# A change to a kernel

A Trainium2 kernel in Tile. Each change is traced through the code before it is run; then its result is given, and at the end why.

## The inputs

From the reference program:

~~~python
D_MODEL = 1024
BATCH = 1
SEQ = 1024
DEPTH = 2
CHUNK = 64
Q_BLOCK = 128
CONV_K = 4
EPS = 1e-6
GLA_HEADS = 4
GLA_DK = 64
GLA_DV = 128
GLA_QK = GLA_HEADS * GLA_DK
GLA_WIDTH = GLA_HEADS * GLA_DV
GLA_GATE_RANK = 16
GLA_GATE_TEMP = 16.0
DIFF_HEADS = 4
DIFF_DH = 64
DIFF_DV = 2 * DIFF_DH
DIFF_QK = DIFF_HEADS * 2 * DIFF_DH
DIFF_WIDTH = DIFF_HEADS * DIFF_DV
MIX_WIDTH = GLA_WIDTH + DIFF_WIDTH
GLA_CONV_WIDTH = 2 * GLA_QK + GLA_WIDTH
SPLIT_SIZES = (GLA_QK, GLA_QK, GLA_WIDTH, GLA_GATE_RANK, GLA_WIDTH,
               DIFF_QK, DIFF_QK, DIFF_WIDTH, DIFF_WIDTH)
IN_WIDTH = 2 * GLA_QK + 2 * GLA_WIDTH + GLA_GATE_RANK + 2 * DIFF_QK + 2 * DIFF_WIDTH
DEPTH_2 = 1
MLA_HEADS = 8
MLA_Q_LORA = 256
MLA_KV_LORA = 128
MLA_NOPE_DIM = 64
MLA_ROPE_DIM = 32
MLA_V_DIM = 64
ROPE_THETA = 10000.0
SC_DIM = 256
SC_WIDTH = 3
SSD_HEADS = 4
SSD_HEAD_DIM = 64
SSD_GROUPS = 2
SSD_STATE = 128
SSD_CONV_WIDTH = 4
SSD_CHUNK = 128
FFN_DIM = 2816
FFN_CONV_WIDTH = 3
NORM_EPS = 1e-6
def setup_inputs(seed=0):
    out = dict(first_inputs(seed))
    for name, value in second_inputs(seed + 1).items():
        if name != "x":
            out[name + "_2"] = value
    return out
def setup_inputs(seed=0):
    import zlib
    import numpy as np
    out = dict(_drawn_inputs(seed))
    spreads = {}
    factors = {'norm_g': 5.982,
     'b_gk': 8.0,
     'gla_norm_g': 8.0,
     'qn_g': 8.0,
     'kn_g': 8.0,
     'lam_q1': 5.635,
     'lam_k1': 4.347,
     'lam_q2': 4.485,
     'lam_k2': 5.793,
     'diff_norm_g': 8.0,
     'norm_mix_post_2': 28.408,
     'norm_ffn_pre_2': 20.184,
     'norm_ffn_post_2': 40.248,
     'mla_q_norm_2': 8.0,
     'mla_kv_norm_2': 8.0,
     'ssd_conv_b_2': 25.193,
     'ssd_d_2': 62.608,
     'ssd_norm_2': 37.64,
     'ffn_conv_b_2': 19.897,
     'ssd_dt_bias_2': 8.0,
     'ssd_a_log_2': 5.022}
    for name, (base, spread) in spreads.items():
        noise = np.random.default_rng([zlib.crc32(name.encode()), seed]).standard_normal(out[name].shape)
        drawn = base * np.exp(spread * noise) if base else spread * noise
        out[name] = __import__('jax').numpy.asarray(drawn.astype(out[name].dtype))
    for name, factor in factors.items():
        out[name] = (out[name] * factor).astype(out[name].dtype)
    return out
~~~

## The kernel

This version passes the check below. Parts that the changes do not touch are left out, as marked.

~~~python
import math
from contextlib import ExitStack
import numpy as np
import concourse.bass as bass
import concourse.tile as tile
from concourse import mybir
from concourse.masks import make_identity
F32 = mybir.dt.float32
F32R = mybir.dt.float32r
BF16 = mybir.dt.bfloat16
I32 = mybir.dt.int32
AF = mybir.ActivationFunctionType
ALU = mybir.AluOpType
AX = mybir.AxisListType
PSUM = bass.MemoryType.PSUM
DRAM = bass.MemoryType.DRAM
P = 128
D = 1024
S = 1024
KT = D // P
HALF = 512
NF = 22
WR = 2
EPS = 1e-6
NEG = -1.0e30
MAGIC = float(0x5F3759DF)
PI_SAFE = 3.1415925
def _vec_index():
    off, idx = 0, {}
    def put(name, n):
        nonlocal off
        idx[name] = off
        off += n
# ... lines 34 to 60 left out
VIDX, NVEC = _vec_index()
def build(ctx, tc, io, out, upto=99, dbg=None):
    nc = tc.nc
    V, A, T, G = nc.vector, nc.scalar, nc.tensor, nc.gpsimd
    const = ctx.enter_context(tc.tile_pool(name="const", bufs=1))
    wpool = ctx.enter_context(tc.tile_pool(name="wpool", bufs=2))
    small = ctx.enter_context(tc.tile_pool(name="small", bufs=4))
    dpool = ctx.enter_context(tc.tile_pool(name="dpool", bufs=1, space=DRAM))
    vec = const.tile([P, NVEC], F32, name="vec")
    nc.sync.dma_start(vec, io["vec"])
    def col(name, i=0, p0=0, p1=P):
        j = VIDX[name] + i
        return vec[p0:p1, j:j + 1]
    def col_block(name):
        return vec[:, VIDX[name]:VIDX[name] + KT]
    ident = const.tile([P, P], F32, name="ident")
    make_identity(nc, ident)
    ident_b = const.tile([P, P], BF16, name="ident_b")
    V.tensor_copy(ident_b, ident)
    ones_d = const.tile([P, P], F32, name="ones_d")
    G.memset(ones_d, 1.0 / D)
    ones_h = const.tile([P, P], F32, name="ones_h")
    G.memset(ones_h, 1.0 / 128)
    bones = const.tile([P, P], F32R, name="bones")
# ... lines 85 to 87 left out
    sel = const.tile([P, 4, P], F32, name="sel")
    for j in range(4):
        V.tensor_copy(sel[:, j, :].rearrange("p (g c) -> p g c", c=32), ident[:, 32 * j:32 * j + 32].unsqueeze(1).to_broadcast([P, 4, 32]))
    half = const.tile([P, P], BF16, name="half")
    G.memset(half, 0.0)
    G.memset(half[0:64, 64:128], NEG)
    tri = const.tile([P, P], BF16, name="tri")
    G.memset(tri, 0.0)
    G.affine_select(out=tri, in_=tri, compare_op=ALU.is_ge, fill=NEG, base=0, pattern=[[-1, P]], channel_multiplier=1)
    trit = const.tile([P, P], BF16, name="trit")
    G.memset(trit, 0.0)
    G.affine_select(out=trit, in_=trit, compare_op=ALU.is_ge, fill=NEG, base=0, pattern=[[1, P]], channel_multiplier=-1)
    def rows(shape=(P, S), dt=F32):
        return dpool.tile(list(shape), dt)
    def transpose(dst, src):
        n = src.shape[0]
        T.transpose(dst, src, ident[:n, :n])
    def load_w(src, kt, m=P, pool=None, tag="w", bufs=3, tiles=None):
        hi, lo = tiles or ((pool or wpool).tile([P, kt, m], F32R, tag=tag + e, name="w" + e, bufs=bufs) for e in "hl")
        n = kt * m
        fh, fl = (t.rearrange("p k m -> p (k m)") for t in (hi, lo))
        for a in range(0, n, HALF):
            b = min(n, a + HALF)
            raw = wpool.tile([P, HALF], F32, tag="wr", name="wr", bufs=WR)[:, :b - a]
            nc.sync.dma_start(raw, src[:, a:b])
            with tc.high_priority(offset=150):
                A.activation(fh[:, a:b], raw, AF.Copy)
                V.tensor_tensor(fl[:, a:b], raw, fh[:, a:b].bitcast(F32), ALU.subtract)
        return hi, lo
    def mm3(ps, w, r, start, stop):
        (wh, wl), (rh, rl) = w, r
        T.matmul(ps, wh, rh, start=start, stop=False)
        T.matmul(ps, wh, rl, start=False, stop=False)
        T.matmul(ps, wl, rh, start=False, stop=stop)
    def split(hi, lo, src):
        A.activation(hi, src, AF.Copy)
        V.tensor_tensor(lo, src, hi.bitcast(F32), ALU.subtract)
    def rstd_y(pss, dsts, y, eps=None):
        b = pss[0].shape[1] // 32
        n = b * len(pss)
        x, t = (small.tile([P, 64], F32, tag=f"nw{i}", name=f"nw{i}", bufs=2)[:, :n] for i in range(2))
        for i, (ps, d) in enumerate(zip(pss, dsts)):
# ... lines 130 to 136 left out
        for _ in range(3):
# ... lines 138 to 140 left out
    def spread(dst, y):
        V.transpose(out=dst, in_=y.unsqueeze(2).to_broadcast([P, y.shape[1], 32]))
    def rstd(pss, dsts, eps=None):
        b = pss[0].shape[1] // 32
        y = small.tile([P, 64], F32, tag="nw2", name="nw2", bufs=2)[:, :b * len(pss)]
        rstd_y(pss, dsts, y, eps)
        for i, d in enumerate(dsts):
            spread(d, y[:, i * b:(i + 1) * b])
    def softmax_rows(bank, dst, nk, passes, mask, sums):
        scs = []
        mx = small.tile([P, 2], F32, tag="mx", name="mx")
# ... lines 152 to 162 left out
        if len(scs) == 2:
            V.tensor_tensor(nb, nb, mx[:, 1:2], ALU.min)
        for i, (sc, n0, n1) in enumerate(scs):
            A.activation(dst[:, n0:n1], sc[:, :n1 - n0], AF.Exp, bias=nb, accum_out=sums[:, i:i + 1])
    def hsl(hf):
        return slice(hf * HALF, (hf + 1) * HALF)
    HT, hpool = [], []
    for hf in range(2):
        hpool.insert(0, ExitStack())
        hp = hpool[0].enter_context(tc.tile_pool(name=f"H{hf}", bufs=1, side="right"))
        HT.insert(0, [hp.tile([P, KT, HALF], F32R, name=f"H{e}{hf}") for e in "hl"])
    def hk(k, c0, c1):
        hf, o = divmod(c0, HALF)
        return tuple(t[:, k, o:o + c1 - c0] for t in HT[hf])
    def gemm_cols(ps, w, c0, c1, m=P):
        hi, lo = w
        for k in range(KT):
            mm3(ps, (hi[:, k, :m], lo[:, k, :m]), hk(k, c0, c1), k == 0, k == KT - 1)
# ... lines 181 to 183 left out
    def norm_split(t, xm, k, c0, c1, r, gcol, shift=None):
        V.scalar_tensor_tensor(t, xm, gcol(k), r, ALU.mult, ALU.mult)
        hi, lo = hk(k, c0, c1)
        if shift is None:
            split(hi, lo, t)
        else:
            A.activation(hi, t, AF.Identity, bias=shift(k))
            V.scalar_tensor_tensor(lo, t, shift(k), hi.bitcast(F32), ALU.add, ALU.subtract)
    mods = [[const.tile([P, KT], F32, name=f"mod{l}{p}") for p in range(3)] for l in range(2)]
    g1s = [const.tile([P, KT], F32, name=f"g1_{l}") for l in range(2)]
    PRE = (2, 4, 5)
    pre = {}
    pres = ExitStack()
    with ExitStack() as es:
        prep = pres.enter_context(tc.tile_pool(name="prep", bufs=1, space=PSUM, reuse_waits="tile"))
        pool = es.enter_context(tc.tile_pool(name="init", bufs=1))
        xt = [pool.tile([P, S], F32, name=f"x{k}") for k in range(KT)]
        crow = pool.tile([P, D], F32, name="crow")
        nc.sync.dma_start(crow, io["c"].to_broadcast([P, D]))
        for k in range(KT):
            nc.sync.dma_start(xt[k], io["xT"][k])
        t = pool.tile([P, S], F32, tag="sq0", name="sq0", bufs=2)
        A.activation(t, crow, AF.Tanh, scale=0.5)
        V.scalar_tensor_tensor(crow, t, 1.0, crow, ALU.add, ALU.mult)
        for j in PRE:
            pre[j] = [prep.tile([P, HALF], F32, name=f"pre{j}{hf}") for hf in range(2)]
        pss = pre[PRE[-1]]
        for k in range(KT):
            t = pool.tile([P, S], F32, tag="sq0", name="sq0", bufs=2)
            A.activation(t, xt[k], AF.Square)
            for hf in range(2):
                T.matmul(pss[hf], ones_d, t[:, hsl(hf)], start=k == 0, stop=k == KT - 1)
        rs = [pool.tile([P, HALF], F32, name=f"rs{hf}") for hf in range(2)]
# ... lines 217 to 219 left out
        for k in range(KT):
            acs = []
            for part in range(2):
                wt = pool.tile([P, D], F32, tag="adw", name="adw", bufs=4)
                nc.sync.dma_start(wt, io["w_ada0"][part, k])
                ac = small.tile([P, 1], F32, tag="ac", name="ac")
                V.scalar_tensor_tensor(wt, wt, 0.5, crow, ALU.mult, ALU.mult, accum_out=ac)
# ... lines 227 to 230 left out
            if k == 0:
                for j in PRE:
                    wi[j] = load_w(io["w_in"][0, j], KT, pool=pool, tag="wi", bufs=len(PRE))
            for hf in range(2):
                t = pool.tile([P, HALF], F32, tag="nt", name="nt", bufs=2)
                norm_split(t, xt[k][:, hsl(hf)], k, hf * HALF, (hf + 1) * HALF, rs[hf], lambda k: g1s[0][:, k:k + 1], lambda k: mods[0][0][:, k:k + 1])
            for j in PRE:
                for hf in range(2):
                    mm3(pre[j][hf], (wi[j][0][:, k, :], wi[j][1][:, k, :]), hk(k, hf * HALF, (hf + 1) * HALF), k == 0, k == KT - 1)
    od = dpool.tile([KT, P, S], F32, name="od")
    mixers, mixps = ExitStack(), ExitStack()
    L = mixers.enter_context(tc.tile_pool(name="L", bufs=1, reuse_waits="tile"))
    def wk(dt=F32, shape=(P, S)):
        return L.tile(list(shape), dt, tag="w", name="w", bufs=9)
    def sh(dt=F32, shape=(P, HALF)):
        return L.tile(list(shape), dt, tag="s", name="s", bufs=8)
    def big(tag, dt=F32, shape=(P, S)):
        return L.tile(list(shape), dt, tag=tag, name=tag, bufs={"w": 9, "p": 4, "ev": 2, "z": 2, "ah": 2, "al": 2}.get(tag, 1))
    def long():
        return big("al", F32, (P, HALF))
    preu = {}
    for j in PRE:
        preu[j] = wk()
        for hf in range(2):
            A.activation(preu[j][:, hsl(hf)], pre[j][hf], AF.Copy)
    pres.close()
    pm = mixps.enter_context(tc.tile_pool(name="pm", bufs=1, space=PSUM, reuse_waits="tile"))
    pc = mixps.enter_context(tc.tile_pool(name="pc", bufs=3, space=PSUM, reuse_waits="tile"))
    pt = mixps.enter_context(tc.tile_pool(name="pt", bufs=2, space=PSUM, reuse_waits="tile"))
    px = mixps.enter_context(tc.tile_pool(name="px", bufs=1, space=PSUM, reuse_waits="tile"))
    g.one_mm = False
    turns = {}
    def turn(name, n):
        turns[name] = (turns.get(name, -1) + 1) % n
        return turns[name]
    def mm_tile():
        return pm.tile([P, HALF], F32, tag="mb" if not g.one_mm and turn("mm", 2) else "ma", name="mm")
    def sc_tile():
        if g.one_mm and turn("sc", 4) == 3:
            return pm.tile([P, HALF], F32, tag="mb", name="sc")
        return pc.tile([P, HALF], F32, tag="sc", name="sc")
    def proj_steps(src, dst):
        w = load_w(src, KT)
        for hf in range(2):
            ps = mm_tile()
            gemm_cols(ps, w, hf * HALF, (hf + 1) * HALF)
            A.activation(dst[:, hsl(hf)], ps, AF.Copy)
            yield
    def proj(src, dst):
        for _ in proj_steps(src, dst):
            pass
    def tokens(dst, src, scale=1.0):
        for q in range(2):
            ps = pt.tile([P, 4, P], F32, tag="tp", name="tp")
            for i in range(4):
                transpose(ps[:, i, :], src[:, (4 * q + i) * P:(4 * q + i + 1) * P])
            A.activation(dst[:, 4 * q:4 * q + 4, :], ps, AF.Copy, scale=scale)
    def silu2(z):
        for hf in range(2):
            t, zh = sh(), z[:, hsl(hf)]
            A.activation(t, zh, AF.Tanh, scale=0.5)
            V.scalar_tensor_tensor(zh, t, 1.0, zh, ALU.add, ALU.mult)
    def token_cols(v, n):
        ps = px.tile([P, 4] + list(n), F32, tag="ax", name="tc")
        for j in range(4):
            T.matmul(ps[:, j], sel[:, j, :], v, start=True, stop=True)
        return ps
    def group_rstd(srcs, ones, c0=0, c1=S, eps=None, scale=1.0):
        pss, rs = [], []
        for src in srcs:
            for a in range(c0, c1, HALF):
                n = min(HALF, c1 - a)
                ps = pt.tile([P, HALF], F32, tag="tp", name="ms")[:, :n]
                for i, u in enumerate(src):
                    sq = sh()[:, :n]
                    A.activation(sq, u[:, a:a + n], AF.Square, scale=scale)
# ... lines 307 to 311 left out
                    G.tensor_tensor(lo, sq, hi.bitcast(F32), ALU.subtract)
                    T.matmul(ps, ones, hi, start=True, stop=False)
                    T.matmul(ps, ones, lo, start=False, stop=True)
                pss.append(ps)
        for src in srcs:
# ... lines 317 to 320 left out
    def headnorm(os_, ones, gcol, zs, dsts, c0=0, c1=S, direct=False, eps=None):
        if eps is not None:
            e = small.tile([P, 32], F32, tag="ec", name="ec", bufs=2)[:, :(c1 - c0) // 32]
# ... lines 324 to 326 left out
        for o, z, dst in zip(os_, zs, dsts):
            for a in range(c0, c1, HALF):
# ... lines 329 to 334 left out
                else:
                    nc.sync.dma_start(od[dst][:, a:b], r)
    def load_o(k, c0, c1):
        raw = sh()[:, :c1 - c0]
        nc.sync.dma_start(raw, od[k][:, c0:c1])
        split(*hk(k, c0, c1), raw)
    def sumsq(acc, src, first):
        if first:
            A.activation(acc, src, AF.Square)
        else:
            t = sh()[:, :acc.shape[1]]
            A.activation(t, src, AF.Square)
            V.tensor_tensor(acc, acc, t, ALU.add)
    def col_mean(acc):
        ps = px.tile([P, HALF], F32, tag="ax", name="nps")[:, :acc.shape[1]]
        T.matmul(ps, ones_d, acc, start=True, stop=True)
        return ps
    def slabs(tiles, n):
        return [t[:, a:a + n] for t in tiles for a in range(0, S, n)][:KT]
    cact2 = big("x4")
    nc.sync.dma_start(cact2, io["c"].to_broadcast([P, D]))
    silu2(cact2)
    later = [(0, 2, k) for k in range(KT)] + [(1, p, k) for p in range(3) for k in range(KT)]
    def ada_later(layer):
        if not later or layer == 0 and later[0][:2] == (1, 2):
            return
        l, part, k = later.pop(0)
        ac = small.tile([P, 2], F32, tag="ac2", name="ac")
        for i in range(2):
            wt = sh()
            nc.sync.dma_start(wt, io["w_ada1"][3 * l + part - 2, k, i])
            V.scalar_tensor_tensor(wt, wt, 0.5, cact2[:, hsl(i)], ALU.mult, ALU.mult, accum_out=ac[:, i:i + 1])
        b = VIDX[f"b_ada{l}"] + part * KT + k
        V.scalar_tensor_tensor(mods[l][part][:, k:k + 1], ac[:, 0:1], vec[:, b:b + 1], ac[:, 1:2], ALU.add, ALU.add)
    def layer(l, xsrc, xdst):
        lam_init = 0.8 - 0.6 * math.exp(-0.3 * l)
        win = io["w_in"][l]
        def conv_silu(j, ci):
            u = preu.pop(j, None) if l == 0 else None
            if u is None:
                u = big("p")
                proj(win[j], u)
            acc = wk()
            cw = lambda tap: col(f"conv{l}", tap * 8 + ci)
            A.activation(acc, u, AF.Copy, scale=cw(3))
            for s in (1, 2, 3):
# ... lines 381 to 386 left out
        lp = small.tile([64, 2], F32, tag="lp", name="lp", bufs=1)
        V.tensor_tensor(lp[:, 0:1], vec[0:64, lv:lv + 1], vec[0:64, lv + 1:lv + 2], ALU.mult)
        V.tensor_tensor(lp[:, 1:2], vec[0:64, lv + 2:lv + 3], vec[0:64, lv + 3:lv + 4], ALU.mult)
        lps = px.tile([P, 2], F32, tag="ax", name="ax")
        T.matmul(lps, ones_d[0:64], lp, start=True, stop=True)
        le = small.tile([P, 2], F32, tag="le", name="le", bufs=1)
        A.activation(le, lps, AF.Exp, scale=float(D))
        nlam = const.tile([P, 1], F32, name=f"nlam{l}")
        V.scalar_tensor_tensor(nlam, le[:, 1:2], -lam_init, le[:, 0:1], ALU.add, ALU.subtract)
        dg = const.tile([P, 1], F32, name=f"dg{l}")
        V.tensor_scalar(dg, col(f"diff_g{l}"), 0.5 * (1.0 - lam_init), None, ALU.mult)
        qg = const.tile([P, 1], F32, name=f"qg{l}")
        V.tensor_scalar(qg, col(f"qn{l}"), 0.125, None, ALU.mult)
        kg = col(f"kn{l}")
        gg = const.tile([P, 1], F32, name=f"gg{l}")
        V.tensor_scalar(gg, col(f"gla_g{l}"), 0.5, None, ALU.mult)
        graw = wpool.tile([P, KT, 16], F32, tag="wr", name="wr", bufs=WR)
        nc.sync.dma_start(graw, io["w_glr"][l].rearrange("p (k m) -> p k m", k=KT))
        gw = big("vl", F32R, (P, KT, 32))
        A.activation(gw[:, :, 0:16], graw, AF.Copy)
        V.tensor_tensor(gw[:, :, 16:32], graw, gw[:, :, 0:16].bitcast(F32), ALU.subtract)
        glr = big("vh", F32, (32, S))
        for hf in range(2):
            ps = mm_tile()
            for k in range(KT):
                for i, x in enumerate(hk(k, hf * HALF, (hf + 1) * HALF)):
                    T.matmul(ps[:32], gw[:, k, :], x, start=k == 0 and i == 0, stop=k == KT - 1 and i == 1)
            A.activation(glr[:, hsl(hf)], ps[:32], AF.Copy)
        wgk = long()[0:32, 0:256]
        nc.sync.dma_start(wgk, io["w_gk"][l])
        GQ, GK, GV, GZ, DQ, DK, DV, DZ = 0, 2, 4, 8, 12, 16, 20, 24
        def gla_pair(p):
            mn = wk()
            ab = wk()
            for hf in range(2):
                ps = px.tile([P, HALF], F32, tag="ax", name="ax")
# ... lines 423 to 434 left out
            a = L.tile([P, 16], F32, tag="ga", name="ga", bufs=2)
# ... lines 436 to 439 left out
            V.scalar_tensor_tensor(kc, kc, 0.5, mn, ALU.mult, ALU.mult)
            kt = wk(shape=(P, 8, P))
            tokens(kt, kc)
            vts = []
            for j in range(2):
                vc = conv_silu(GV + 2 * p + j, 4 + 2 * p + j)
                vt = wk(shape=(P, 8, P))
                tokens(vt, vc, 0.5)
                vts.append(vt)
            Ss = [wk(shape=(P, 8, P)), wk(shape=(P, 8, P))]
            prev = None
            for t in range(8):
                for c in range(2):
                    n = 2 * t + c
                    rs = slice(64 * c, 64 * c + 64)
                    ups = px.tile([P, 2, P], F32, tag="ax", name="ax")
                    for j in range(2):
                        T.matmul(ups[:, j, :], kt[rs, t, :], vts[j][rs, t, :], start=True, stop=True)
                    cur = Ss[n // 8][:, n % 8, :]
                    for j in range(2):
                        hs = slice(64 * j, 64 * j + 64)
                        if n == 0:
                            V.tensor_copy(cur[hs], ups[hs, j, :])
                        else:
                            V.scalar_tensor_tensor(cur[hs], prev[hs], a[hs, n:n + 1], ups[hs, j, :], ALU.mult, ALU.add)
                    prev = cur
            qc = conv_silu(GQ + p, p)
            os_ = [wk(), wk()]
            for qt in range(4):
                qb = big("ah", F32, (P, 4, 2, 64))
# ... lines 470 to 474 left out
                ops = px.tile([P, 4, 2, 64], F32, tag="ax", name="ax")
# ... lines 476 to 487 left out
        def diff_prep(h):
            res = Ns()
            res.eps = small.tile([P, 8], F32, tag="el", name="el", bufs=2)
# ... lines 491 to 493 left out
            proj(win[DQ + h], q)
            for i, r in enumerate(group_rstd([[k], [q]], bones)):
                u, c = ((k, kg), (q, qg))[i // 2]
                u = u[:, hsl(i % 2)]
                V.scalar_tensor_tensor(u, u, c, r, ALU.mult, ALU.mult)
            res.k, res.q = [], []
            for a, b in sl:
                t = wk(F32R)
                A.activation(t[a], k[a], AF.Copy)
                V.tensor_tensor(t[b], k[a], t[a].bitcast(F32), ALU.subtract)
                res.k.append(t)
            for hf in range(2):
                hi, lo = wk(F32R), wk(F32R)
                for m, (a, b) in enumerate(sl):
                    A.activation(hi[a, hsl(m)], q[a, hsl(hf)], AF.Copy)
                    nc.gpsimd.dma_start(hi[b, hsl(m)], hi[a, hsl(m)])
# ... lines 510 to 513 left out
            res.vl = big("vl", F32R, (P, 8, P))
            w = load_w(win[DV + h], KT)
            for hf in range(2):
                mm, v = mm_tile(), sh()
                gemm_cols(mm, w, hf * HALF, (hf + 1) * HALF)
                A.activation(v, mm, AF.Copy)
                ps = pt.tile([P, 4, P], F32, tag="tp", name="tp")
# ... lines 521 to 524 left out
        def diff_attn(r, o, sb):
            attn = []
            for i in (2 * sb, 2 * sb + 1):
                nk = (i + 1) * P
                ls = small.tile([P, 2, 2], F32, tag="ls", name="ls")
# ... lines 530 to 538 left out
                cf = small.tile([P, 1], F32, tag="cf", name="cf")
# ... lines 540 to 544 left out
            def mm(kb, c0, ah, al, start, stop):
                mm3(pv[:, c0:], (r.vh[:, kb, :], r.vl[:, kb, :]), (ah, al), start, stop)
# ... lines 547 to 549 left out
        def out_part(c0, c1, xs):
# ... lines 551 to 553 left out
            for m in range(KT):
                w = load_w(io["w_out"][l, m], KT)
                ps = mm_tile()[:, :n]
                gemm_cols(ps, w, c0, c1)
                A.activation(xs[m], ps, AF.Copy, scale=gate[:, m:m + 1])
            for m in range(KT):
                xo = big("ah", F32, (P, HALF))[:, :n]
                nc.sync.dma_start(xo, xsrc[m][:, c0:c1])
                V.tensor_tensor(xs[m], xs[m], xo, ALU.add)
                nc.sync.dma_start(xdst[m][:, c0:c1], xs[m])
                sumsq(acc, xs[m], m == 0)
            r = long()[:, :n]
            rstd([col_mean(acc)], [r])
            for k in range(KT):
                if l == 0:
                    norm_split(sh()[:, :n], xs[k], k, c0, c1, r, lambda k: g1s[1][:, k:k + 1], lambda k: mods[1][0][:, k:k + 1])
                else:
                    norm_split(sh()[:, :n], xs[k], k, c0, c1, r, lambda k: col("mix_pre", k))
        gla_pair(0)
        gla_pair(1)
        for h in range(4):
            r = diff_prep(h)
            o = wk()
            if h < 3:
                for sb in range(4):
# ... lines 579 to 589 left out
        def operand(c0, c1):
            for k in range(7):
                load_o(k, c0, c1)
            headnorm([o], ones_h, dg, [z], [7], c0, c1, True, r.eps)
# ... lines 594 to 596 left out
        operand(HALF, S)
        out_part(0, HALF, slabs([big("ev"), big("ev"), wk(), wk()], HALF))
        out_part(HALF, S, slabs([wk() for _ in range(4)], HALF))
    def pv_tile():
        if turn("pv", 2) == 0:
            g.pv = px.tile([P, HALF], F32, tag="ax", name="pv")
        i = turns["pv"]
        return g.pv[:, 256 * i:256 * i + 256]
    def weighted(attn, sb, mm):
        last = 2 * sb
        for k0 in range(0, last + 2, 2):
            ah = big("ah", F32R, (P, 4, P))
            al = big("al", F32R, (P, 4, P))
            tp = pt.tile([P, 4, P], F32, tag="tp", name="tp")
            bs = [(kb, e) for kb in range(2) for e in range(2) if k0 < last or e >= kb]
            for c, (kb, e) in enumerate(bs):
                transpose(tp[:, c, :], attn[e][:, (k0 + kb) * P:(k0 + kb + 1) * P])
            n = len(bs)
            split(ah[:, :n], al[:, :n], tp[:, :n])
            for kb in range(2):
                c0 = P if n == 3 and kb else 0
                h, lo = (t.rearrange("p c q -> p (c q)")[:, 256 * kb:256 * kb + 256 - c0] for t in (ah, al))
                mm(k0 + kb, c0, h, lo, k0 + kb == 0, k0 + kb == last + 1)
    xd = dpool.tile([KT, P, S], F32, name="xd0")
    xd1 = dpool.tile([KT, P, S], F32, name="xd1")
    xd2 = dpool.tile([KT, P, S], F32, name="xd2")
    yff = [const.tile([P, 16], F32, name=f"yff{i}") for i in range(2)]
    layer(0, io["xT"], xd)
    layer(1, xd, xd1)
    FIRST = (0, NF, 1, NF + 1)
    first = {}
    def mix():
        SSD, SC, CQ, CKV, KR = 0, 8, 14, 16, 17
        win = io["w_in2"]
        qd = dpool.tile([8, 96, S], F32, name="qd")
        kd = dpool.tile([8, 64, S], F32, name="kd")
        krd = dpool.tile([32, S], F32, name="krd")
        vd = dpool.tile([8, P, 8, 64], F32, name="vd")
# ... lines 635 to 637 left out
        c1 = float(np.float32(6.28125))
# ... lines 639 to 641 left out
        for hf in range(2):
            pi_, ang, kq = sh(I32), sh(), sh()
            nc.sync.dma_start(pi_, io["pos"][0:1, hsl(hf)].to_broadcast([P, HALF]))
            V.tensor_copy(ang, pi_)
            V.tensor_scalar(ang, ang, col("inv_freq"), None, ALU.mult)
# ... lines 647 to 655 left out
        def latent(j, n, ones, gain, scale):
            us = []
            for i in range(n):
                u = big("ev")
                proj(win[j + i], u)
                us.append(u)
            res = [(wk(F32R), wk(F32R)) for _ in us]
            for hf, r in enumerate(group_rstd([us], ones, scale=scale)):
                for i, u in enumerate(us):
                    uh = u[:, hsl(hf)]
                    V.scalar_tensor_tensor(uh, uh, gain[:, i:i + 1], r, ALU.mult, ALU.mult)
                    split(res[i][0][:, hsl(hf)], res[i][1][:, hsl(hf)], uh)
            return res
        def up(ps, w, k0, lat, hf):
            for k, (hi, lo) in enumerate(lat):
                mm3(ps, (w[0][:, k0 + k, :], w[1][:, k0 + k, :]), (hi[:, hsl(hf)], lo[:, hsl(hf)]), k == 0, k == len(lat) - 1)
        def up_tile():
            return sc_tile() if turn("up", 5) > 1 else mm_tile()
        def load_up(nm, tag):
            return load_w(io[nm], 8, tiles=[big(tag, F32R, (P, 8, P)) for _ in range(2)])
        qgain = small.tile([P, 2], F32, tag="qg", name="qg", bufs=1)
        V.tensor_scalar(qgain, vec[:, VIDX["q_norm"]:VIDX["q_norm"] + 2], 96.0 ** -0.5, None, ALU.mult)
# ... lines 678 to 682 left out
        for hf in range(2):
# ... lines 684 to 686 left out
            V.tensor_tensor(t[64:96], t[64:96], u[64:96], ALU.add)
            nc.sync.dma_start(krd[:, hsl(hf)], t[64:96])
        for t in range(8):
            ps, e = up_tile(), sh()
            a, b = (c[:, t * P:(t + 1) * P] for c in ckv[0])
            vh, vl = (w[:, 4:8, :].rearrange("p k m -> p (k m)") for w in wkv)
            T.matmul(ps, a, vh, start=True, stop=False)
            T.matmul(ps, a, vl, start=False, stop=False)
            T.matmul(ps, b, vh, start=False, stop=True)
            A.activation(e, ps, AF.Copy)
            nc.sync.dma_start(vd[:, :, t, :].rearrange("h p c -> p h c"), e.rearrange("p (h c) -> p h c", h=8))
        for w, lat, dst in ((wkv, ckv, kd), (wqn, cq, qd)):
            for p in range(4):
                for hf in range(2):
                    ps, t = up_tile(), sh()
                    up(ps, w, p * len(lat), lat, hf)
                    A.activation(t, ps, AF.Copy)
                    nc.sync.dma_start(dst[2 * p:2 * p + 2, 0:64, hsl(hf)], t)
        for quad in range(2):
            for hf in range(2):
# ... lines 707 to 711 left out
                V.tensor_tensor(t, t, u, ALU.add)
                nc.sync.dma_start(qd[4 * quad:4 * quad + 4, 64:96, hsl(hf)], t)
        dt, ab, u1 = (big("p", F32, (4, S)) for _ in range(3))
        dtb = col("dt_bias", 0, 0, 4)
# ... lines 716 to 723 left out
        ea = small.tile([4, 1], F32, tag="ea", name="ea", bufs=1)
# ... lines 725 to 735 left out
        pick = small.tile([P, 4], F32R, tag="pick", name="pick", bufs=1)
        V.tensor_tensor(pick, ident[:, 0:4], ident[:, 32:36], ALU.add)
        dps = pt.tile([P, 2, 8, 4], F32, tag="tp", name="dps")
# ... lines 739 to 741 left out
        dtc, nacs, aend, wend, dec = (L.tile([P, 8, 4], F32, name=f"dt{i}") for i in range(5))
        V.tensor_copy(dtc, dps[:, 0])
        V.tensor_scalar(nacs, dps[:, 1], -1.0, None, ALU.mult)
        def acs_rows(ps, h, hf, mask):
            T.matmul(ps, pick[:, h:h + 1].to_broadcast([P, P]), acs2[:, hsl(hf)], start=True, stop=not mask)
            if mask:
                T.matmul(ps, ident_b, trit.unsqueeze(1).to_broadcast([P, 4, P]), start=False, stop=True)
        def conv_silu(ci):
            u = big("ev")
            proj(win[SSD + 2 + ci], u)
            acc = wk()
            cw = lambda tap: col("ssd_conv", tap * 6 + ci)
            A.activation(acc, u, AF.Identity, scale=cw(3), bias=col("ssd_conv_b", ci))
            for s_ in (1, 2, 3):
# ... lines 756 to 765 left out
        for gi in range(2):
            xs = conv_silu(gi)
            Bm = conv_silu(2 + gi)
            Cm = conv_silu(4 + gi)
            xt_ = wk(shape=(P, 8, P))
            bt = wk(shape=(P, 8, P))
            tokens(xt_, xs)
            tokens(bt, Bm)
            dcs = []
            E = big("p")
            for j in range(2):
                h = 2 * gi + j
                dc = wk(shape=(P, 8, P))
                for hf in range(2):
                    ps = px.tile([P, 4, P], F32, tag="ax", name="ax")
                    acs_rows(ps, h, hf, False)
                    V.tensor_copy(aend[:, 4 * hf:4 * hf + 4, h], ps[:, :, P - 1])
                    js = slice(64 * j, 64 * j + 64)
                    A.activation(E[js, hsl(hf)], ps[js].rearrange("p c t -> p (c t)"), AF.Exp)
                    ps2 = px.tile([P, 4, P], F32, tag="ax", name="ax")
# ... lines 786 to 799 left out
            for c in range(7):
                st = px.tile([P, P], F32, tag="ax", name="ax")
# ... lines 802 to 809 left out
            for hf in range(2):
                yo = pt.tile([P, 4, P], F32, tag="tp", name="yo")
# ... lines 812 to 822 left out
                yd = pc.tile([P, 4, P], F32, tag="sc", name="yd")
                for c in range(4):
                    cc = 4 * hf + c
                    gp = px.tile([P, P], F32, tag="ax", name="ax")
# ... lines 827 to 837 left out
            ys.append(y)
        for hf, r in enumerate(group_rstd([ys], ones_d, scale=2.0)):
            for gi in range(2):
                yh = ys[gi][:, hsl(hf)]
                V.scalar_tensor_tensor(yh, yh, col("ssd_norm", gi), r, ALU.mult, ALU.mult)
                nc.sync.dma_start(od[6 + gi][:, hsl(hf)], yh)
        def short_conv(i):
            cg = big("ev")
# ... lines 846 to 850 left out
            yield from proj_steps(win[SC + i], bg)
            cw = lambda tap: col("sc_conv", tap * 2 + i)
            for hf in range(2):
                a, b = hf * HALF, (hf + 1) * HALF
# ... lines 855 to 859 left out
                V.tensor_tensor(t, t, bg[:, a:b], ALU.mult)
                nc.sync.dma_start(od[4 + i][:, a:b], t)
        def head(h):
            r = Ns()
            r.j = h % 2
            if r.j == 0:
                g.rl = small.tile([P, 2, 8, 2], F32, tag="rl", name="rl", bufs=2)
                G.memset(g.rl[:, :, 0:4, 1], 0.0)
            r.rl, r.ls = g.rl, g.rl[:, r.j]
            for nm in ("q", "k"):
                hi, lo = wk(F32R, (96, S)), wk(F32R, (96, S))
                for hf in range(2):
                    raw = sh(F32, (96, HALF))
                    if nm == "q":
                        nc.sync.dma_start(raw, qd[h][:, hsl(hf)])
                    else:
                        nc.sync.dma_start(raw[0:64], kd[h][:, hsl(hf)])
                        nc.sync.dma_start(raw[64:96], krd[:, hsl(hf)])
                    split(hi[:, hsl(hf)], lo[:, hsl(hf)], raw)
                setattr(r, nm, (hi, lo))
            r.v = big(("vh", "vl")[r.j], F32R, (P, 8, P))
            vr = sh(F32, (P, 8, 64))
            nc.sync.dma_start(vr, vd[h])
            split(r.v[:, :, 0:64], r.v[:, :, 64:128], vr)
            return r
        def mla(r, o, sb):
# ... lines 886 to 894 left out
            def mm(kb, c0, ah, al, start, stop):
                T.matmul(pv[:, c0:], r.v[:, kb, :], ah, start=start, stop=False)
                T.matmul(pv[:, c0:], r.v[:, kb, :], al, start=False, stop=stop)
            weighted(attn, sb, mm)
            t2 = sh(F32, (64, HALF))[:, :256]
            A.activation(t2, pv[64:128], AF.Copy)
            V.tensor_tensor(o[64 * r.j:64 * r.j + 64, sb * 256:(sb + 1) * 256], pv[0:64], t2, ALU.add)
        def scaled(o, rl, c0, c1):
            b0, n = c0 // P, (c1 - c0) // P
            l = small.tile([P, 2, 8], F32, tag="lc", name="lc", bufs=2)[:, :, :n]
# ... lines 905 to 907 left out
            y = small.tile([P, 32], F32, tag="yl", name="yl", bufs=2)[:, :4 * n]
            for j in range(2):
                hs = slice(64 * j, 64 * j + 64)
                V.tensor_copy(y[hs].rearrange("p (i j) -> p j i", j=4), ps[hs, :, j, :])
            for i, a in enumerate(range(c0, c1, HALF)):
                t = sh()
                spread(t, y[:, 16 * i:16 * i + 16])
                V.tensor_tensor(t, t, o[:, a:a + HALF], ALU.mult)
                yield a, t
        def out_part(c0, c1, xs, other):
            hf, n = c0 // HALF, HALF
            acc = long()
            for m in range(KT):
                w = load_w(io["w_out2"][m], KT)
                ps = mm_tile()
                gemm_cols(ps, w, c0, c1)
# ... lines 924 to 930 left out
            for m in range(KT):
                nc.sync.dma_start(xos[m], xd1[m][:, c0:c1])
            for m in range(KT):
                xo = xos[m]
                V.scalar_tensor_tensor(xs[m], xs[m], col("mix_post", m), r, ALU.mult, ALU.mult)
                V.tensor_tensor(xs[m], xs[m], xo, ALU.add)
                hi, lo = hk(m, c0, c1)
                A.activation(hi, xs[m], AF.Copy, scale=col("ffn_pre", m))
                V.scalar_tensor_tensor(lo, xs[m], col("ffn_pre", m), hi.bitcast(F32), ALU.mult, ALU.subtract)
                nc.sync.dma_start(xd2[m][:, c0:c1], xs[m])
                sumsq(acc, xs[m], m == 0)
            rstd_y([col_mean(acc)], [sh()], yff[hf])
        def operand(c0, c1, o):
            for k in (0, 1, 4, 5, 6, 7):
                load_o(k, c0, c1)
            split(*hk(3, c0, c1), next(scaled(o, r0.rl, c0, c1))[1])
        def take(steps, n=1):
            for _ in range(n):
                next(steps, None)
        g.one_mm = True
        heads = {0: head(0)}
        os_ = {}
        for pair in range(3):
            o = os_[pair] = big("z")
            for h in (2 * pair, 2 * pair + 1):
                heads[h + 1] = head(h + 1)
                if h in (2, 4):
                    for a, t in scaled(os_[pair - 1], heads[h - 2].rl, 0, S):
                        nc.sync.dma_start(od[pair - 1][:, a:a + HALF], t)
                for sb in range(4):
                    mla(heads[h], o, sb)
            if pair < 2:
                take(short_conv(pair), 99)
        r0, r1 = heads[6], head(7)
        for a, t in scaled(os_[2], heads[4].rl, 0, S):
            split(*hk(2, a, a + HALF), t)
        o = big("z")
        for r in (r0, r1):
            for sb in (0, 1):
                mla(r, o, sb)
        operand(0, HALF, o)
        g.one_mm = False
        for r in (r0, r1):
            for sb in (2, 3):
                mla(r, o, sb)
        operand(HALF, S, o)
        four = lambda: [big("ev"), big("ev"), big("p"), big("x4")]
        ws = lambda: [wk() for _ in range(4)]
        take(out_part(0, HALF, slabs(four(), HALF), ws), 99)
        for j, tags in zip(FIRST[2:], (("z", "z"), ("vh", "vl"))):
            first[j] = load_w(io["w_up"][j], KT, tiles=[big(t, F32R, (P, KT, P)) for t in tags])
        take(out_part(HALF, S, slabs(ws(), HALF), four), 99)
    mix()
    mixps.close()
    with ExitStack() as es:
        pm = es.enter_context(tc.tile_pool(name="Fpm", bufs=4, space=PSUM, reuse_waits="tile"))
        pd = es.enter_context(tc.tile_pool(name="Fpd", bufs=3, space=PSUM, reuse_waits="tile"))
        px = es.enter_context(tc.tile_pool(name="Fpx", bufs=1, space=PSUM, reuse_waits="tile"))
        u_tile = wk
        def cv_tile():
            return big("ev" if turn("cv", 3) else "x4")
        pre2 = {j: u_tile() for j in FIRST}
        ws = {j: first.get(j) or load_w(io["w_up"][j], KT) for j in FIRST}
        rff = wk()
        for hf in range(2):
            spread(rff[:, hsl(hf)], yff[hf])
        def up_half(w, u, hf):
            ps = pm.tile([P, HALF], F32, tag="mm", name="mm")
            gemm_cols(ps, w, hf * HALF, (hf + 1) * HALF)
            V.tensor_tensor(u[:, hsl(hf)], ps, rff[:, hsl(hf)], ALU.mult)
        def conv(j, u, c0, c1):
            acc = cv_tile()[:, :c1 - c0]
            cw = lambda tap: col("ffn_conv", tap * 2 * NF + j)
            A.activation(acc, u[:, c0:c1], AF.Identity, scale=cw(2), bias=col("ffn_conv_b", j))
            for s_ in (1, 2):
                o = s_ if c0 == 0 else 0
                V.scalar_tensor_tensor(acc[:, o:], u[:, c0 + o - s_:c1 - s_], cw(2 - s_), acc[:, o:], ALU.mult, ALU.add)
            return acc
        def g_tiles():
            tile_ = (lambda dt: big("z", dt)) if turn("g", 3) == 2 else wk
            return tile_(F32R), tile_(F32R)
        def gated(f, ug, uu, gh, gl, c0, c1):
            ga = conv(f, ug, c0, c1)
            ua = conv(NF + f, uu, c0, c1)
            A.activation(ga, ga, AF.Silu)
            V.tensor_tensor(ga, ga, ua, ALU.mult)
            split(gh[:, c0:c1], gl[:, c0:c1], ga)
        def load_d(f):
            return load_w(io["w_down"][f], 1, D, tiles=[big("p", F32R, (P, 1, D)) for _ in range(2)])
        ya = {}
        def yat(m, c0, c1):
            hf, o = divmod(c0, HALF)
            if (m, hf) not in ya:
                if m < 6:
                    ya[m, hf] = sh() if m < 4 else big(("ah", "al")[m - 4], F32, (P, HALF))
                else:
                    y = big(("vh", "vl")[m - 6])
                    ya[m, 0], ya[m, 1] = y[:, hsl(0)], y[:, hsl(1)]
            return ya[m, hf][:, o:o + c1 - c0]
        def down(gs, m, c0, c1, first):
            n = c1 - c0
            ps = pd.tile([P, HALF], F32, tag="dn", name="dn")[:, :n]
            for i, (gh, gl, w) in enumerate(gs):
                ms = slice(m * P, (m + 1) * P)
                mm3(ps, (w[0][:, 0, ms], w[1][:, 0, ms]), (gh[:, c0:c1], gl[:, c0:c1]), i == 0, i == 1)
            y = yat(m, c0, c1)
            if first:
                V.tensor_copy(y, ps)
            else:
                V.tensor_tensor(y, ps, y, ALU.add)
        for hf in range(2):
            for j in FIRST:
                up_half(ws[j], pre2[j], hf)
        def up_tile(j):
            u = pre2.pop(j, None)
            if u is None:
                w = load_w(io["w_up"][j], KT)
                u = u_tile()
                for hf in range(2):
                    up_half(w, u, hf)
            return u
        for f0 in range(0, NF - 2, 2):
            gs = []
            for f in (f0, f0 + 1):
                ug = up_tile(f)
                uu = up_tile(NF + f)
                gh, gl = g_tiles()
                gated(f, ug, uu, gh, gl, 0, S)
                gs.append((gh, gl))
            gs = [(gh, gl, load_d(f0 + i)) for i, (gh, gl) in enumerate(gs)]
            for m in range(KT):
                for hf in range(2):
                    down(gs, m, hf * HALF, (hf + 1) * HALF, f0 == 0)
        last = (NF - 2, NF - 1)
        us = {j: u_tile() for f in last for j in (f, NF + f)}
        gs = [g_tiles() for f in last]
        sqt = [t.bitcast(F32) for t in g_tiles()]
        xo = {}
        def ups(hf):
            for i, f in enumerate(last):
                for j in (f, NF + f):
                    up_half(load_w(io["w_up"][j], KT), us[j], hf)
                gated(f, us[f], us[NF + f], gs[i][0], gs[i][1], hf * HALF, (hf + 1) * HALF)
        def downs(c0, c1, on_pe):
            n = c1 - c0
            ps = px.tile([P, HALF], F32, tag="ax", name="nps")[:, :n]
            if not on_pe:
                acc = cv_tile()[:, :n]
            for m in range(KT):
                down(gs, m, c0, c1, False)
                y = yat(m, c0, c1)
                t = sqt[m % 2][:, hsl(m // 2 % 2)][:, :n]
                A.activation(acc if m == 0 and not on_pe else t, y, AF.Square)
                if on_pe:
                    T.matmul(ps, ones_d, t, start=m == 0, stop=m == KT - 1)
                elif m:
                    V.tensor_tensor(acc, acc, t, ALU.add)
            if not on_pe:
                T.matmul(ps, ones_d, acc, start=True, stop=True)
            return ps
        def scale_of(ps):
            r = cv_tile()[:, :ps.shape[1]]
            rstd([ps], [r])
            return r
        def finish(c0, c1, r):
            for m in range(KT):
                y = yat(m, c0, c1)
                V.scalar_tensor_tensor(y, y, col("ffn_post", m), r, ALU.mult, ALU.mult)
                V.tensor_tensor(y, y, xo[m, c0 // HALF][:, c0 % HALF:c0 % HALF + c1 - c0], ALU.add)
                nc.sync.dma_start(out[m][:, c0:c1], y)
        ups(0)
        gs = [gs[i] + (load_d(f),) for i, f in enumerate(last)]
        hpool[0].close()
        xp = es.enter_context(tc.tile_pool(name="X", bufs=1, side="right", reuse_waits="tile"))
        for h in range(2):
            xt = xp.tile([P, KT, HALF], F32, name=f"xo{h}")
            for m in range(KT):
                xo[m, h] = xt[:, m, :]
                nc.sync.dma_start(xo[m, h], xd2[m][:, hsl(h)])
        ups(1)
        ps = downs(0, HALF, False)
        r1 = scale_of(ps)
        ps = downs(HALF, HALF + 256, True)
        r2 = scale_of(ps)
        ps3 = downs(HALF + 256, S, True)
        finish(0, HALF, r1)
        finish(HALF, HALF + 256, r2)
        finish(HALF + 256, S, scale_of(ps3))
    hpool[1].close()
    mixers.close()
    if dbg is not None:
        src = {1: xd, 2: xd1, 25: xd2}.get(upto, od)
        for k in range(KT):
            nc.sync.dma_start(dbg[k], src[k])
def _cols(w, cols, kt):
    m = w[:, cols]
    return np.ascontiguousarray(m.reshape(kt, P, -1).transpose(1, 0, 2).reshape(P, -1))
def _chan(v):
    return np.asarray(v).reshape(-1, P).T
def _rep(v):
    v = np.asarray(v).reshape(-1)
    return np.tile(v, P // v.size)[:, None]
def _pad(v, p0=0):
    r = np.zeros((P, 1), np.float32)
    v = np.asarray(v).reshape(-1)
    r[p0:p0 + v.size, 0] = v
    return r
def layout(inputs):
    i = {k: np.asarray(v) for k, v in inputs.items()}
    a = {}
    vec = np.zeros((P, NVEC), np.float32)
    def put(name, arr):
        vec[:, VIDX[name]:VIDX[name] + arr.shape[1]] = arr
    put("c", _chan(i["c"]))
    for l in range(2):
        put(f"norm_g{l}", _chan(i["norm_g"][l]))
        put(f"b_ada{l}", _chan(i["b_ada"][l]))
        put(f"conv{l}", np.concatenate([_chan(i["conv_w"][l, t]) for t in range(4)], 1))
        put(f"b_gk{l}", _chan(i["b_gk"][l]))
        put(f"qn{l}", _rep(i["qn_g"][l]))
        put(f"kn{l}", _rep(i["kn_g"][l]))
        put(f"gla_g{l}", _chan(i["gla_norm_g"][l]))
        put(f"diff_g{l}", _chan(i["diff_norm_g"][l]))
        put(f"lam{l}", np.concatenate([_pad(i[n][l]) for n in ("lam_q1", "lam_k1", "lam_q2", "lam_k2")], 1))
    for nm in ("mix_pre", "mix_post", "ffn_pre", "ffn_post"):
        put(nm, _chan(i[f"norm_{nm}_2"][0]))
    a["xT"] = np.ascontiguousarray(i["x"][0].T).reshape(KT, P, S)
    ada = i["w_ada"].reshape(2, D, 3, KT, P).transpose(0, 2, 3, 4, 1).reshape(6, KT, P, D)
    a["w_ada0"] = ada[:2]
    a["w_ada1"] = ada[2:].reshape(4, KT, P, 2, HALF).transpose(0, 1, 3, 2, 4)
    a["c"] = i["c"]
# ... lines 1162 to 1185 left out
    a["w_out2"] = np.stack([_cols(i["w_out_2"][0], np.arange(c, c + P), KT) for c in range(0, D, P)])
    a["w_up"] = np.stack([_cols(i["ffn_w_up_2"][0], np.arange(c, c + P), KT) for c in range(0, 2 * NF * P, P)])
    a["w_down"] = i["ffn_w_down_2"][0].reshape(NF, P, D)
    a["pos"] = i["positions_2"]
    put("q_norm", _chan(i["mla_q_norm_2"][0]))
# ... lines 1191 to 1205 left out
def kernel(**inputs):
    import concourse.bacc as bacc
    from concourse.bass_utils import run_bass_kernel_spmd
    arrays = {f"in_{k}_dram": v for k, v in layout(inputs).items()}
    nc = bacc.Bacc("TRN2", target_bir_lowering=False, num_devices=1)
    io = {k[3:-5]: nc.dram_tensor(k, v.shape, mybir.dt.from_np(v.dtype), kind="ExternalInput").ap() for k, v in arrays.items()}
    out = nc.dram_tensor("out_0_dram", (KT, P, S), F32, kind="ExternalOutput").ap()
    with tile.TileContext(nc) as tc, ExitStack() as ctx:
        build(ctx, tc, io, out)
    r = run_bass_kernel_spmd(nc, [arrays], core_ids=[0])
    return np.ascontiguousarray(np.asarray(r.results[0]["out_0_dram"]).reshape(D, S).T).reshape(1, S, D)
~~~

## The check

Each version is built for the chip and then run in the instruction-level simulator with its race detector on. The run must end, and the outputs must be finite and agree with the reference within bounds. A version can fail by a data race, a semaphore race, a deadlock, NaN or inf, wrong values, a read of memory that it has not written, or a refusal by the build. The simulator fills memory that was never written with NaN and refuses most reads of bytes that still belong to an earlier tile. Tile gives a tile its slot at its first write; tiles of one tag take their slots in the order in which the code first writes them, while other ready work may be reordered; a deadlock over slots is found when the kernel is built. The race detector takes semaphore waits and drains, with what follows from them, as order. Queue order serves between TensorE's matmuls and transposes, except in the row-tile case below; on another engine it does not order a compute instruction's write after an earlier compute instruction's read, whatever the distance. It also counts as data races, when nothing orders them, two engines on one PSUM bank and 32-partition quadrant, reads included; two matmuls from different row tiles of one tiling mode into one bank and quadrant; and two Pool instructions in which different Q7 cores both read or both write the same 16 partitions, the cores being counted from each operand's start partition. A wait on an engine's compute instruction covers its earlier compute instructions. Most reads of SBUF or PSUM bytes last written under another tensor's name are refused, padding included.

## Change 1, to the kernel above

~~~diff
--- before.py
+++ after.py
@@ -1049,27 +1049,33 @@
                 for hf in range(2):
                     up_half(w, u, hf)
             return u
-        for f0 in range(0, NF - 2, 2):
+        def pair_down(gs, f0, hfs):
+            for hf in hfs:
+                for m in range(KT):
+                    down(gs, m, hf * HALF, (hf + 1) * HALF, f0 == 0)
+        def pair(f0, tiles):
             gs = []
             for f in (f0, f0 + 1):
                 ug = up_tile(f)
                 uu = up_tile(NF + f)
-                gh, gl = g_tiles()
+                gh, gl = tiles()
                 gated(f, ug, uu, gh, gl, 0, S)
                 gs.append((gh, gl))
-            gs = [(gh, gl, load_d(f0 + i)) for i, (gh, gl) in enumerate(gs)]
-            for m in range(KT):
-                for hf in range(2):
-                    down(gs, m, hf * HALF, (hf + 1) * HALF, f0 == 0)
+            return [(gh, gl, load_d(f0 + i)) for i, (gh, gl) in enumerate(gs)]
+        for f0 in range(0, NF - 4, 2):
+            pair_down(pair(f0, g_tiles), f0, range(2))
+        ahead = iter([[wk(F32R), wk(F32R)], [big("z", F32R), big("z", F32R)]])
+        before = pair(NF - 4, lambda: next(ahead))
         last = (NF - 2, NF - 1)
         us = {j: u_tile() for f in last for j in (f, NF + f)}
-        gs = [g_tiles() for f in last]
-        sqt = [t.bitcast(F32) for t in g_tiles()]
+        sqt = [u_tile() for _ in range(2)]
         xo = {}
         def ups(hf):
-            for i, f in enumerate(last):
+            for f in last:
                 for j in (f, NF + f):
                     up_half(load_w(io["w_up"][j], KT), us[j], hf)
+        def gates(hf):
+            for i, f in enumerate(last):
                 gated(f, us[f], us[NF + f], gs[i][0], gs[i][1], hf * HALF, (hf + 1) * HALF)
         def downs(c0, c1, on_pe):
             n = c1 - c0
@@ -1098,22 +1104,30 @@
                 V.scalar_tensor_tensor(y, y, col("ffn_post", m), r, ALU.mult, ALU.mult)
                 V.tensor_tensor(y, y, xo[m, c0 // HALF][:, c0 % HALF:c0 % HALF + c1 - c0], ALU.add)
                 nc.sync.dma_start(out[m][:, c0:c1], y)
+        def residual(tile_, hf):
+            for m in range(0, KT, 2):
+                t = tile_()
+                for i in range(2):
+                    xo[m + i, hf] = t[:, hsl(i)]
+                    nc.sync.dma_start(xo[m + i, hf], xd2[m + i][:, hsl(hf)])
         ups(0)
-        gs = [gs[i] + (load_d(f),) for i, f in enumerate(last)]
         hpool[0].close()
         xp = es.enter_context(tc.tile_pool(name="X", bufs=1, side="right", reuse_waits="tile"))
-        for h in range(2):
-            xt = xp.tile([P, KT, HALF], F32, name=f"xo{h}")
-            for m in range(KT):
-                xo[m, h] = xt[:, m, :]
-                nc.sync.dma_start(xo[m, h], xd2[m][:, hsl(h)])
-        ups(1)
+        gs = [[xp.tile([P, S], F32R, name=f"g{e}{i}") for e in "hl"] for i in range(2)]
+        gates(0)
+        gs = [(*gs[i], load_w(io["w_down"][f], 1, D, tiles=[xp.tile([P, 1, D], F32R, name=f"d{e}{i}") for e in "hl"])) for i, f in enumerate(last)]
+        residual(cv_tile, 0)
+        pair_down(before, NF - 4, (0,))
         ps = downs(0, HALF, False)
         r1 = scale_of(ps)
+        finish(0, HALF, r1)
+        ups(1)
+        gates(1)
+        residual(u_tile, 1)
+        pair_down(before, NF - 4, (1,))
         ps = downs(HALF, HALF + 256, True)
         r2 = scale_of(ps)
         ps3 = downs(HALF + 256, S, True)
-        finish(0, HALF, r1)
         finish(HALF, HALF + 256, r2)
         finish(HALF + 256, S, scale_of(ps3))
     hpool[1].close()
~~~

### Trace

**Step 1. The hunks, in order.**
- Hunk 1a: the loop over pairs becomes `pair_down(gs, f0, hfs)` and `pair(f0, tiles)`. The order of `down` changes from m-outer to half-outer. Tags touched, among others: "w", "z", "p", and PSUM "dn".
- Hunk 1b: the loop stops at `NF - 4`. Pair 18 becomes `before`, with tiles from `ahead` (two "w", then two "z"). Its down products are delayed.
- Hunk 1c: `sqt` becomes two "w" tiles. `gated` leaves `ups` and goes into `gates(hf)`.
- Hunk 2a: `residual(tile_, hf)` puts eight [128, 512] blocks into four [128, 1024] tiles taken from `tile_`.
- Hunk 2b: pool X now holds four `g` tiles and four `d` tiles instead of the two `xo` tiles.
- Hunk 2c: the half-0 residual comes from `cv_tile` (tags "ev" and "x4"), and the half-1 residual from `u_tile` (tag "w"). `finish(0, HALF, r1)` moves ahead of `ups(1)`.

**Step 2. Are all the pairs covered, with the right first flag?**
`range(0, NF - 4, 2)` is `range(0, 18, 2)`: the first trip is f0=0, a middle one f0=8, the last f0=16. `before` covers 18 and 19, and `last` covers 20 and 21. `f0 == 0` makes the copy into `y` occur only in the first pair, for all 16 (m, half) blocks. `pair_down(before, 18, (0,))` and later `(1,)` add with first false. Each block therefore still receives eleven contributions. The allocation order of `ya` does change: on half 0 it takes m=0..3 as `sh()`, m=4,5 as "ah" and "al", and m=6,7 as the halves of "vh" and "vl". On half 1 it adds four more `sh()`, one more "ah" and one more "al". The "s" total is 8 of 8, and "ah" and "al" reach 2 of 2 each. The counts close.

**Step 3. Does closing `hpool[0]` remove an operand that `ups(1)` needs?**
`HT.insert(0, ...)` and `hpool.insert(0, ...)` run for hf=0 and then hf=1, so `hpool[0]` is the pool of `HT[0]`. `hk` uses `HT[0]` for columns 0 to 511. `ups(1)` reads `HT[1]`, whose pool is `hpool[1]`, closed at the end. `ups(0)`, the last reader of `HT[0]`, precedes the close. This is clean.

**Step 4. Does pool X fit in the freed place?**
The freed pool held two tiles of KT·HALF·4 = 16384 bytes per partition, 32768 in all. The new X holds four [P, 1024] F32R tiles at 4096 bytes and four [P, 1, 1024] F32R tiles at 4096 bytes, which is again 32768. The names `gh0, gl0, gh1, gl1, dh0, dl0, dh1, dl1` are distinct. `gates(hf)` writes the g tiles through `split` before `downs` reads that half, and `load_w` writes the d tiles in full (two 512-column pieces). The space is equal to what it was.

**Step 5. Does the "w" tag, with nine slots, hold?**
Live from before the loop: `rff`, read by `up_half` until `ups(1)`. In `pair(18, ...)`: u18 and u40, then gh and gl of 18, then u19 and u41. The u tiles are released after their `gated`. Then come `us` (4) and `sqt` (2). At `downs(0, HALF, False)` the live set is 1 + 2 + 4 + 2 = 9, exactly the slots.
`residual(u_tile, 1)` asks for four more. By then `gates(1)` has been the last reader of the four `us` tiles and `ups(1)` the last of `rff`, so five slots return without needing anything later. No cycle arises in "w".

**Step 6. Tags "p" and "z".**
Each pair uses four "p" tiles through `load_d`. `before` keeps four of four, and the last two weights now go to X, so nothing asks for a fifth. For "z", `turn("g", 3)`, if it starts at 0, gives the z pair at calls 2, 5, ..., 17. Call 17 belongs to f=17, whose reader `pair_down(..., 16, ...)` is earlier in the code than `before`. Whatever the phase, at most two z tiles of a consumed pair precede. This closes.

**Step 7. Does the "ev"/"x4" rotation hold the half-0 residual?**
`cv_tile` is `big("ev" if turn("cv", 3) else "x4")`. `big` takes its bufs from `{"w": 9, "p": 4, "ev": 2, "z": 2, "ah": 2, "al": 2}.get(tag, 1)`: "ev" has two slots and "x4" one. That is three tiles in all.
`residual(cv_tile, 0)` runs m = 0, 2, 4, 6 and calls `tile_()` four times. Each tile is first written by `nc.sync.dma_start(xo[m + i, hf], ...)`. The only readers are in `finish(0, HALF, r1)`: `V.tensor_tensor(y, y, xo[m, c0 // HALF]...)`. So no residual tile is released before that `finish` has read it.
Is there an early reader that frees one? `finish` first multiplies `y` by `r`, and `r` is `r1`, from `scale_of(ps)`. `ps` comes from `downs(0, HALF, False)`, which allocates `acc = cv_tile()`; `scale_of` then allocates `r = cv_tile()`. These two come after the four residual tiles in the code.

**Step 8. The six successive calls, by each phase of the turn.**
- Phase 0: x4, ev, ev, x4, ev (`acc`), ev (`r`). Residuals 1, 2 and 3 fill all three slots. Residual 4 waits for residual 1, and `acc` waits for residual 2 or 3.
- Phase 1: ev, ev, x4, ev, x4 (`acc`), ev (`r`). Residual 4 waits for residual 1 or 2, and `acc` waits for residual 3.
- Phase 2: ev, x4, ev, ev, ev (`acc`), x4 (`r`). Residual 4 waits for residual 1 or 3, and `acc` comes behind it in "ev".

In every phase `acc` cannot get a slot until a residual tile is released. That release needs `finish`, which needs `r1`, which needs `ps`, which needs `acc`. The circle is closed.

**Step 9. Can reordering open it?**
Could `acc` be written before the residual tiles? Tiles of one tag are first written in code order, so in each tag the residual comes first. Could the free tiles of `gates(0)` help? They only return the three slots already counted. Could `xo` tiles be released by halves? A release depends on all accessors of a tile, and both halves are read in `finish`. No schedule opens the circle: `acc` stands in the same tags behind residual tiles whose only reader is `finish`, which needs `r1`.

**Step 10. The remaining places.**
`sqt` is F32 "w", written by ScalarE before any matmul or add reads it. Half-1 residuals are read in the last two `finish` calls after their DMA. The PSUM tags are unchanged. The left-out lines do not define `cv_tile`, `big`, `downs` or `scale_of`.

**Step 11. Weighing.**
The sums, pools and "w" slots close. The one certain fault is the half-0 residual in the conv tags: four long-lived tiles plus `acc` and `r` over three slots, with a cyclic wait in every phase. It is met while slots are assigned, before any simulated run. The forecast is a deadlock over slots, found at the build.

Verdict before the run: it deadlocks (chance of passing: 3 in 100).

### Result

The version deadlocked.

~~~text
DeadlockException: Deadlock detected!
Tile ev_21264 (needed by I-21265, InstDMACopy from kernel.py::1112) is waiting for a slot of tag 'ev' (without tag= or offset=, a tile's tag is its name) of pool 'L' (bufs=2); all of that tag's slots are held by ev_21255, ev_21261.
Tile x4_21332 (needed by I-21341, InstActivation from kernel.py::1089) is waiting for a slot of tag 'x4' (without tag= or offset=, a tile's tag is its name) of pool 'L' (bufs=1); all of that tag's slots are held by x4_21258.
Tile w_21631 (needed by I-21632, InstDMACopy from kernel.py::1112) is waiting for a slot of tag 'w' (without tag= or offset=, a tile's tag is its name) of pool 'L' (bufs=9); all of that tag's slots are held by w_21053, w_21054, w_21055, w_21056, w_21057, w_21058, w_21622, w_21625, w_21628.
If the tiles on a line above must be live at the same time, raise bufs= for their tag or give some of them another tag.
  line 1227, in kernel: with tile.TileContext(nc) as tc, ExitStack() as ctx:
~~~

## Trying a fix

Steps 7 to 9 found this. `ev_21264` is the fourth half-0 residual; `ev_21255`, `ev_21261` and `x4_21258` are the first three. `x4_21332` is `acc`. The `w` line is a consequence: `gates(1)` is blocked. The repair needs four slots outside both conv tags; `before`'s spent "p" weights supply them.

~~~diff
--- before.py
+++ after.py
@@ -1117,13 +1117,13 @@
         gates(0)
         gs = [(*gs[i], load_w(io["w_down"][f], 1, D, tiles=[xp.tile([P, 1, D], F32R, name=f"d{e}{i}") for e in "hl"])) for i, f in enumerate(last)]
-        residual(cv_tile, 0)
         pair_down(before, NF - 4, (0,))
         ps = downs(0, HALF, False)
         r1 = scale_of(ps)
+        pair_down(before, NF - 4, (1,))
+        residual(lambda: big("p"), 0)
         finish(0, HALF, r1)
         ups(1)
         gates(1)
         residual(u_tile, 1)
-        pair_down(before, NF - 4, (1,))
         ps = downs(HALF, HALF + 256, True)
         r2 = scale_of(ps)
~~~

Tag "p" has four slots, and nothing asks for it after the residual. Its previous holders now have their last reader earlier in the code. The conv tags carry only conv tiles, `acc` and the scales. Half 1 asks "w" for four, which `rff` and the `us` tiles return. No space is added. The remaining risk is a race or a build refusal around pool X that the deadlock hid. Chance of passing: 86 in 100.

The patched version passed the check.

The run confirms that the cycle is gone and that nothing hidden by it fails in the simulator; the patched version was not run on a chip. It cures the fault, at a price in order: the half-0 residual now stands behind `downs(0, HALF, False)` in the code and its loads wait for the last readers of `before`'s weights, and pair 18's half-1 products were moved ahead of `finish(0, HALF, r1)` and `ups(1)`. "The repair needs four slots outside both conv tags" is too strong: by the code, "ev" tiles used in turn behind `r1` would also do.

## Why change 1 failed

The rule is Tile's, and `big` sets the slot counts: a slot returns only after all accessors of its tile, and nothing that they depend on may wait for a slot of the tag while no other slot of it can come free. `residual(cv_tile, 0)` keeps four tiles until `finish(0, HALF, r1)`, which itself needs `acc` from the same tags. Before the change the residual lived in pool X, in two tiles of its own, so no conv tile, sum or scale ever competed with it.

On a chip. The build stops while the instructions are being ordered, so no program exists and nothing reaches a chip.

The trace in hindsight. The forecast was right, and steps 7 and 9 decided it. Step 8 is false in two phases. "Phase 1: ev, ev, x4, ev, x4 (`acc`), ev (`r`)" should end ev (`acc`), x4 (`r`), since turns run 1, 2, 0, 1, 2, 0. Its "`acc` waits for residual 3" falls with that: `acc` would stand behind residual 4 in ev. In phase 2, "ev, x4, ev, ev, ev (`acc`), x4 (`r`)" should end x4 (`acc`), ev (`r`), so "`acc` comes behind it in "ev"" is false: it waits in x4 for residual 2. The cycle survives both corrections. The phase was left open, though 40 calls in the pairs and 4 in `gates(0)` fix it at 44 mod 3 = 2. The failing run confirms that reordering did not open the cycle. No second fault was named, and the patched version showed none.

To carry over. When long-lived data moves into a rotating scratch tag, count the tiles live until their last reader against the tag's slots, and check whether that reader depends on a later tile of the same tags.
